# A change to a kernel

A Trainium2 kernel in Tile. Each change is traced through the code before it is run; then its result is given, and at the end why.

## The inputs

From the reference program:

~~~python
D_MODEL = 1024
BATCH = 1
SEQ = 256
DEPTH = 2
GRID_W = 64
CTX_LEN = 256
EPS = 1e-6
N_BRANCH = 3
D_CONV_MIX = D_MODEL
SSD_D_INNER = D_MODEL
SSD_HEADDIM = 64
SSD_HEADS = SSD_D_INNER // SSD_HEADDIM
SSD_GROUPS = 2
SSD_STATE = 128
SSD_CHUNK = 128
XBC_DIM = SSD_D_INNER + 2 * SSD_GROUPS * SSD_STATE
NA_HEADS = 16
NA_HEAD_DIM = 64
NA_WIDTH = NA_HEADS * NA_HEAD_DIM
NA_KH = 8
NA_KW = 16
ROPE_BASE = 10000.0
D_FF = 4 * D_MODEL
IN_SPLITS = (D_CONV_MIX, D_CONV_MIX, D_CONV_MIX, SSD_D_INNER, XBC_DIM, 2 * SSD_HEADS, NA_WIDTH, NA_WIDTH, NA_WIDTH, N_BRANCH * D_MODEL)
IN_COLS = sum(IN_SPLITS)
IN_NAMES = ('conv_b', 'conv_c', 'conv_x', 'ssd_z', 'ssd_xbc', 'ssd_dt', 'na_q', 'na_k', 'na_v', 'gate')
kernel_name = 'hybrid_dit_conv_ssd_na_block'
_first_inputs = setup_inputs
_narrow_inputs = setup_inputs
~~~

The reference program's inputs, by name, type and shape:

~~~text
x: float32 [1, 256, 1024]
c: float32 [1, 1024]
ctx: float32 [1, 256, 1024]
c_ctx: float32 [1024]
w_ada: float32 [2, 1024, 6144]
b_ada: float32 [2, 6144]
norm1_w: float32 [2, 1024]
w_in: float32 [2, 1024, 11808]
conv_mix_w: float32 [2, 3, 1024]
ssd_conv_w: float32 [2, 3, 1536]
ssd_conv_b: float32 [2, 1536]
ssd_a_log: float32 [2, 2, 16]
ssd_dt_bias: float32 [2, 2, 16]
ssd_d: float32 [2, 2, 16]
ssd_norm_w: float32 [2, 1024]
na_rpb: float32 [2, 16, 15, 31]
w_br_conv: float32 [2, 1024, 1024]
w_br_ssd: float32 [2, 1024, 1024]
w_br_na: float32 [2, 1024, 1024]
w_out: float32 [2, 1024, 1024]
norm2_w: float32 [2, 1024]
w_ff1: float32 [2, 1024, 4096]
w_ff2: float32 [2, 4096, 1024]
final_norm_w: float32 [1024]
~~~

## The kernel

This version passes the check below. Parts that the changes do not touch are left out, as marked.

~~~python
import math
from contextlib import ExitStack
import numpy as np
import concourse.bass as bass
import concourse.tile as tile
from concourse import mybir
from concourse.masks import make_identity
F32 = mybir.dt.float32
F32R = mybir.dt.float32r
I32 = mybir.dt.int32
BF16 = mybir.dt.bfloat16
AF = mybir.ActivationFunctionType
ALU = mybir.AluOpType
AX = mybir.AxisListType
PSUM = bass.MemoryType.PSUM
P = 128
DEPTH = 2
D = 1024
KT = D // P
L = 256
CTX = 256
T = L + CTX
H = 16
EPS = 1e-6
FILL = -1.0e30
EB = 3
GRID_W = 64
NA_KH, NA_KW = 8, 16
C_CONVB, C_CONVC, C_CONVX, C_Z, C_XBC, C_DT = 0, 1024, 2048, 3072, 4096, 5632
C_Q, C_K, C_V, C_GATE = 5664, 6688, 7712, 8736
XBC = (8, 9, 0, 1, 2, 3, 4, 5, 6, 7, 10, 11)
NG = 3
FS = 1
FF = 2
AT = ((0, 1, 1), (0, 1, 1))
EACT = (0, 4)
RATE = (0.96, 0.7)
# ... lines 38 to 48 left out
        for _ in range((0, 1, 1, 1, 1, 1, 1, 2)[j]):
# ... lines 50 to 59 left out
ORDER = granule_order()
GIDX = {n: i for i, n in enumerate(ORDER)}
V_BADA, V_N1, V_N2, V_CM, V_SW, V_SB, V_D, V_SN, V_FN, NV = 0, 48, 56, 64, 88, 124, 136, 152, 160, 168
class Fill:
    def __init__(self):
        self.q = []
    def add(self, gen):
        self.q.append(gen)
    def step(self, n=1):
        for _ in range(n):
            while self.q:
                try:
                    next(self.q[0])
                    break
                except StopIteration:
                    self.q.pop(0)
            else:
                return
    def drain(self):
        while self.q:
            self.step()
    def tick(self, rate):
        self.i = getattr(self, "i", 0.0) + rate
        while self.i >= 1.0:
            self.i -= 1.0
            self.step()
def build(tc, xT, cc, crow, vec, dtb, w_ada, w_adt, wg, rpb, rope, tri, out):
    nc = tc.nc
    V, S, G, PE = nc.vector, nc.scalar, nc.gpsimd, nc.tensor
    es = ExitStack()
    mult, add, sub = ALU.mult, ALU.add, ALU.subtract
    def pool(name, bufs=1, **kw):
        return tc.tile_pool(name=name, bufs=bufs, reuse_waits="tile", **kw)
# ... lines 93 to 95 left out
    dp = es.enter_context(tc.tile_pool(name="dp", bufs=1, space=bass.MemoryType.DRAM))
    pm = es.enter_context(tc.tile_pool(name="pm", bufs=4, space=PSUM))
    pq = es.enter_context(tc.tile_pool(name="pq", bufs=4, space=PSUM))
    def act(o, i, f=AF.Copy, **kw):
        return S.activation(o, i, f, **kw)
    def tt(o, a, b, op):
        return V.tensor_tensor(o, a, b, op)
    def stt(o, a, s, b, op0, op1):
        return V.scalar_tensor_tensor(o, a, s, b, op0, op1)
    def bc(ap, n):
        sh = list(ap.shape)
        return ap.unsqueeze(len(sh)).broadcast_to(sh + [n])
    vecs = cp.tile([P, DEPTH, NV], F32, name="vecs")
    nc.scalar.dma_start(vecs, vec)
    cin = cp.tile([P, KT, 2], F32, name="cin")
    nc.sync.dma_start(cin, cc)
    trif = cp.tile([P, 2, P], F32, name="trif")
    nc.gpsimd.dma_start(trif, tri)
    dtbt = cp.tile([P, DEPTH, 64], F32, name="dtbt")
    nc.gpsimd.dma_start(dtbt, dtb)
    ident = cp.tile([P, P], F32, name="ident")
    make_identity(nc, ident)
    ones = cp.tile([P, P], F32, name="ones")
    V.memset(ones, 1.0)
    LE, GE = 0, 1
    gb = cp.tile([P, 1], F32, name="gb")
    RS = 0.5 * math.log(2.0) / 2.0 ** 23
    V.memset(gb, RS * (127.0 - 0.0430) * 2.0 ** 23)
    cw = cp.tile([P, DEPTH, 48], F32, name="cw")
    V.tensor_scalar(cw, vecs[:, :, V_SW:V_SW + 48], 0.5, None, mult)
    dsum = cp.tile([P, DEPTH, 8], F32, name="dsum")
    tt(dsum, vecs[:, :, V_D:V_D + 8], vecs[:, :, V_D + 8:V_D + 16], add)
    def exp_small(pl, tags, o, x):
        sh = list(x.shape)
        k = pl.tile(sh, F32, tag=tags[0], name="ek")
        V.tensor_scalar(k, x, 1.0 / math.log(2.0), 1.5 * 2.0 ** 23, mult, add)
        V.tensor_scalar(k, k, 1.5 * 2.0 ** 23, None, sub)
        r = pl.tile(sh, F32, tag=tags[1], name="er")
        stt(r, k, -0.693359375, x, mult, add)
        stt(r, k, 2.12194440e-4, r, mult, add)
        p = pl.tile(sh, F32, tag=tags[2], name="ep")
        V.tensor_scalar(p, r, 1.0 / 5040, None, mult)
        for n in (720, 120, 24, 6, 2, 1):
            stt(p, p, 1.0 / n, r, add, mult)
        V.tensor_scalar(k, k, 127.0, 2.0 ** 23, add, mult)
        ki = pl.tile(sh, I32, tag=tags[3], name="ei")
        V.tensor_copy(ki, k)
        stt(o, p, 1.0, ki.bitcast(F32), add, mult)
    negA = cp.tile([P, DEPTH, 32], F32, name="negA")
    def neg_a(pl):
        alog = pl.tile([P, DEPTH, 32], F32, tag="nsq", name="alog", bufs=2)
        V.tensor_scalar(alog, dtbt[:, :, 32:64], -87.0, 88.0, ALU.max, ALU.min)
        exp_small(pl, ("ne0", "ne1", "ne2", "ne3"), negA, alog)
        V.tensor_scalar(negA, negA, -1.0, None, mult)
    ct = cp.tile([P, KT, 2], F32, name="ct")
    act(ct, cin, AF.Tanh, scale=0.5)
    ch = cp.tile([P, KT, 2], F32, name="ch")
    V.tensor_scalar(ch, cin, 0.5, None, mult)
    cs = cp.tile([P, KT, 32], F32, name="cs")
    V.memset(cs, 0.0)
    stt(cs[:, :, 0:2], ct, 1.0, ch, add, mult)
    mod = [cp.tile([P, 2, 48], F32, name=f"mod{l}") for l in range(DEPTH)]
    fill = Fill()
    def raw_tile(src):
        r = wp.tile([P, 1024], F32, tag="raw", name="raw", bufs=3)
        nc.sync.dma_start(r, src)
        return r
    def granule(l, name, pl=None):
        r = raw_tile(wg[l, GIDX[name]])
        pl, n = (wp, 2) if pl is None else (pl, NG)
        wh = pl.tile([P, 1024], F32R, tag="wh", name="wh", bufs=n)
        act(wh, r)
        wl = pl.tile([P, 1024], F32R, tag="wl", name="wl", bufs=n)
        tt(wl, r, wh, sub)
        return wh.rearrange("p (k c) -> p k c", k=8), wl.rearrange("p (k c) -> p k c", k=8)
    def products(o, w, src, c0, c1, late_low=False):
        (wh, wl), (xh, xl) = w, src
        terms = [(wh, xh, k) for k in range(8)], [(wh, xl, k) for k in range(8)], [(wl, xh, k) for k in range(8)]
        if late_low:
            terms = terms[0] + terms[2] + terms[1]
        else:
            terms = [t for pair in zip(terms[0], terms[1]) for t in pair] + terms[2]
        for i, (a, b, k) in enumerate(terms):
            PE.matmul(o, a[:, k, :], b[k][:, c0:c1], start=i == 0, stop=i == 23)
    def proj(l, name, src, c0, c1, late_low=False):
        w = granule(l, name)
        ps = pm.tile([P, 512], F32, tag="mm", name="mm")
        o = ps[:, 0:c1 - c0]
        products(o, w, src, c0, c1, late_low)
        return o
    def proj_group(ws, src, segs, use, mid=None):
        for si, seg in enumerate(segs):
            pss = [pm.tile([P, seg[1] - seg[0]], F32, tag="mm", name="mm") for _ in ws]
            (xh, xl), n = src, 0
            for step in range(3):
                for i, w in enumerate(ws):
                    for k in range(8):
                        PE.matmul(pss[i], w[step == 1][:, k, :], (xh, xh, xl)[step][k][:, seg[0]:seg[1]],
                                  start=step == 0 and k == 0, stop=step == 2 and k == 7, skip_group_check=True)
                    if step == 2:
                        use(i, pss[i], seg)
                    if mid is not None:
                        mid(si, step, i)
    def ada(pl):
        ps = pq.tile([P, 512], F32, tag="sm", name="ada")
        for k in range(8):
            for hf in range(2):
                w = pl.tile([P, 1024], F32, tag="ar", name="ar", bufs=12)
# ... lines 204 to 209 left out
        sb = wp.tile([P, 512], F32, tag="ar", name="adas", bufs=2)
        act(sb, ps)
        pt = pq.tile([P, 4, P], F32, tag="sm", name="adat")
        for s in range(4):
            PE.transpose(pt[:, s, :], sb[:, s * P:(s + 1) * P], ident)
        pv = pt.rearrange("p s (b t) -> p s b t", b=4)
        for t in range(2):
            tt(mod[0][:, t, 0:16].rearrange("p (b s) -> p b s", b=4), pv[:, :, :, t].rearrange("p s b -> p b s"),
               vecs[:, 0, V_BADA:V_BADA + 16].rearrange("p (b s) -> p b s", b=4), add)
        yield
    def ada_rows(rows, pl, tag, bufs, jpl, jtag):
        cb = []
        for t in range(2):
            c_ = pl.tile([P, 1024], F32, tag=tag, name="cb", bufs=bufs)
            nc.gpsimd.dma_start(c_, crow[t])
            h_ = wp.tile([P, 1024], F32, tag="ar", name="ch", bufs=2)
            act(h_, c_, AF.Tanh, scale=0.5)
            stt(h_, h_, 1.0, c_, add, mult)
            act(c_, h_, AF.Copy, scale=0.5)
            cb.append(c_)
        yield
        for i in rows:
            l, v = divmod(i + 2, 6)
            nt = 1 if l == 1 and v >= 2 else 2
            acc = cp.tile([P, 2, 8], F32, tag="racc", name="racc")
            for j in range(8):
                w = wp.tile([P, 1024], F32, tag="ar", name="ar", bufs=2)
                nc.sync.dma_start(w, w_adt[i * 8 + j])
                for t in range(nt):
                    o = w if t == nt - 1 else jpl.tile([P, 1024], BF16, tag=jtag, name="aj", bufs=2)
                    V.scalar_tensor_tensor(o, w, 1.0, cb[t], mult, mult, accum_out=acc[:, t, j:j + 1])
                if j == 7:
                    for t in range(nt):
                        tt(mod[l][:, t, v * 8:v * 8 + 8], acc[:, t, :], vecs[:, l, V_BADA + v * 8:V_BADA + v * 8 + 8], add)
                yield
    def run(gen):
        for _ in gen:
            pass
    def rstd_of(pl, acc, n, width):
        m = width // P
        ps = pq.tile([P, m], F32, tag="sm", name="nrm")
        for i in range(m):
            PE.matmul(ps[:, i:i + 1], acc[:, i * P:(i + 1) * P], ones[:, 0:1], start=True, stop=True, skip_group_check=True)
        v = pl.tile([P, m], F32, tag="nv", name="nv")
        V.tensor_scalar(v, ps, 1.0 / n, EPS, mult, add)
        y = pl.tile([P, m], F32, tag="ny", name="ny")
        act(y, v.bitcast(I32), AF.Exp, scale=-RS, bias=gb)
        t = pl.tile([P, m], F32, tag="nt", name="nt")
        for _ in range(2):
            tt(t, v, y, mult)
            stt(t, t, -0.5, y, mult, mult)
            stt(y, t, 1.5, y, add, mult)
        dg = pl.tile([P, m, P], F32, tag="ndg", name="ndg")
        for i in range(m):
            V.tensor_scalar(dg[:, i, :], ident, y[:, i:i + 1], None, mult)
        o = pq.tile([P, width], F32, tag="sm", name="nrb")
        PE.matmul(o, ones, dg.rearrange("p a b -> p (a b)"), start=True, stop=True)
        r = pl.tile([P, width], F32, tag="nr", name="nr")
        act(r, o)
        return r
    def sumsq(pl, acc, h, first):
        if first:
            act(acc, h, AF.Square)
        else:
            s = pl.tile(list(h.shape), F32, tag="nsq", name="nsq", bufs=2)
            act(s, h, AF.Square)
            tt(acc, acc, s, add)
    def norm_acc(pl, t):
        return pl.tile([P, L], F32, tag=f"nacc{t}", name="nacc")
    def norm_stats(pl, tiles, seg):
        acc = norm_acc(pl, seg[2])
        for k in range(8):
            sumsq(pl, acc, tiles[k][:, seg[0]:seg[1]], k == 0)
        return rstd_of(pl, acc, D, L)
    def norm_mod(pl, l, tiles, wv, sc, sh):
        w2 = pl.tile([P, 2, 8], F32, tag="nw", name="nw")
        xh = [xp.tile([P, T], F32R, tag=f"xh{k}", name=f"xh{k}") for k in range(8)]
        xl = [xp.tile([P, T], F32R, tag=f"xl{k}", name=f"xl{k}") for k in range(8)]
        def seg_mod(seg, y):
            c0, c1, t = seg
            stt(w2[:, t, :], mod[l][:, t, sc * 8:sc * 8 + 8], 1.0, vecs[:, l, wv:wv + 8], add, mult)
            t_ = [pl.tile([P, L], F32, tag=f"nt{k}", name="nt") for k in range(8)]
            for k in range(8):
                stt(t_[k], tiles[k][:, c0:c1], w2[:, t, k:k + 1], y, mult, mult)
                act(xh[k][:, c0:c1], t_[k], AF.Identity, bias=mod[l][:, t, sh * 8 + k:sh * 8 + k + 1])
            for k in range(8):
                stt(xl[k][:, c0:c1], t_[k], mod[l][:, t, sh * 8 + k:sh * 8 + k + 1], xh[k][:, c0:c1], add, sub)
        return (xh, xl), seg_mod
    def conv3(o, src, nseq, w0, w1, w2, bias):
        o3 = o.rearrange("p (s t) -> p s t", s=nseq)
        s3 = src.rearrange("p (s t) -> p s t", s=nseq)
        if bias is None:
            act(o, src, AF.Copy, scale=w1)
        else:
            act(o, src, AF.Identity, scale=w1, bias=bias)
        stt(o3[:, :, 1:], s3[:, :, 0:255], w0, o3[:, :, 1:], mult, add)
        stt(o3[:, :, 0:255], s3[:, :, 1:], w2, o3[:, :, 0:255], mult, add)
    def ssd(l, sp, dtr, xs, bcT, full):
        pt = pq.tile([P, 4, P], F32, tag="sm", name="dtt")
        for c in range(4):
            PE.transpose(pt[:, c, :], dtr[:, c * P:(c + 1) * P], ident)
        def small(tag):
            return sp.tile([P, 4, 32], F32, tag=tag, name=tag)
        x = small("dx")
        tt(x, pt[:, :, 0:32], dtbt[:, l, 0:32].unsqueeze(1).broadcast_to([P, 4, 32]), add)
        u = small("du")
        stt(u, x, -1.0, x, mult, ALU.min)
        V.tensor_scalar(u, u, -87.0, None, ALU.max)
        exp_small(sp, ("ds", "dr", "dp", "dz"), u, u)
# ... lines 319 to 327 left out
        for n in (15, 13, 11, 9, 7, 5, 3):
            stt(p, p, 1.0 / n, z, add, mult)
        stt(p, p, 1.0, s, add, mult)
        V.tensor_scalar(p, p, 2.0, None, mult)
        dt = small("dt")
# ... lines 333 to 337 left out
        pa = pq.tile([48, 4, P], F32, tag="sm", name="aT")
# ... lines 339 to 342 left out
        cum = sp.tile([48, 4, P], F32, tag="cum", name="cum")
# ... lines 344 to 348 left out
        off = sp.tile([48, 4, 8], F32, tag="off", name="off")
# ... lines 350 to 361 left out
        cumd = dp.tile([32, 4, P], F32, tag="cumd", name="cumd")
        for d in range(2):
            nc.gpsimd.dma_start(cumd[d * 16:d * 16 + 16], cum[d * 32:d * 32 + 16])
        rest = sp.tile([48, 4, P], F32, tag="E", name="rest", bufs=EB)
        V.memset(rest, 0.0)
        ends = sp.tile([48, 4, 48], F32, tag="ends", name="ends")
# ... lines 368 to 376 left out
        ps = pq.tile([P, 2, 4, 48], F32, tag="sm", name="cumt")
# ... lines 378 to 380 left out
        pe_ = pq.tile([P, 4, 48], F32, tag="sm", name="cume")
        PE.matmul(pe_, ones[0:48, :], ends, start=True, stop=True)
        cumt = sp.tile([P, 4, 32], F32, tag="cumt", name="cumt")
# ... lines 384 to 394 left out
        def behind():
            while late:
                late.pop(0)()
        init = [None, None]
        for seq in (1, 0):
# ... lines 400 to 402 left out
            for c in chunks:
                cols = slice(c * P, (c + 1) * P)
                xt[c] = sp.tile([P, 1024], F32, tag="xt", name="xt", bufs=2)
                for hf in range(2):
                    pt = pq.tile([P, 4, P], F32, tag="sm", name="xtt")
# ... lines 408 to 410 left out
                pt = pq.tile([P, 4, P], F32, tag="sm", name="btt")
                for g in range(2):
                    PE.transpose(pt[:, g, :], bcT[g][:, cols], ident)
                bt[c] = sp.tile([P, 2, P], F32, tag="bt", name="bt", bufs=2)
                act(bt[c], pt[:, 0:2, :])
                if outp:
                    pt = pq.tile([P, 2, P], F32, tag="sm", name="sct")
                    for g in range(2):
                        PE.matmul(pt[:, g, :], bcT[g][:, cols], bcT[2 + g][:, cols], start=True, stop=True)
                    sf[c] = sp.tile([P, 2, 2, P], F32, tag="sf", name="sf", bufs=2)
# ... lines 421 to 424 left out
            for d in range(2):
                order = chunks if d == 0 else chunks[::-1]
                st = init[d]
                for i, c in enumerate(order):
# ... lines 429 to 431 left out
                    xw = sp.tile([P, 1024], F32, tag="xw", name="xw")
                    tt(xw.rearrange("p (h q) -> p h q", h=16), xt[c].rearrange("p (h q) -> p h q", h=16),
                       bc(wS[:, c, d * 16:d * 16 + 16], 64), mult)
                    nst = sp.tile([P, 1024], F32, tag="st", name="st", bufs=4)
# ... lines 436 to 438 left out
                    for g in range(2):
                        ps = pq.tile([P, 512], F32, tag="sm", name="stp")
# ... lines 441 to 451 left out
            for c in chunks:
                cols = slice(c * P, (c + 1) * P)
                dirs = [d for d in range(2) if before[c, d] is not None]
                yo = sp.tile([P, 1024], F32, tag="xw", name="yo")
                for g in range(2):
                    o3 = yo[:, g * 512:g * 512 + 512].rearrange("p (h q) -> p h q", h=8)
                    for n, d in enumerate(dirs):
                        ps = pq.tile([P, 8, 64], F32, tag="sm", name="yop")
# ... lines 460 to 464 left out
                        else:
                            t = sp.tile([P, 8, 64], F32, tag="t1", name="yt")
# ... lines 467 to 469 left out
                for qd in range(4):
                    g = qd // 2
                    hs = [d * 16 + qd * 4 for d in range(2)]
                    t0 = sp.tile([P, 4, P], F32, tag="t0", name="t0", bufs=2)
                    t1 = sp.tile([P, 4, P], F32, tag="t1", name="t1")
                    for d, t in ((0, t0), (1, t1)):
                        E = sp.tile([P, 4, P], F32, tag="E", name="E", bufs=EB)
# ... lines 477 to 489 left out
                    def product(c=c, cols=cols, qd=qd, yo=yo, t0=t0):
                        yp = pq.tile([P, 2, P], F32, tag="sm", name="yp")
# ... lines 492 to 505 left out
    def rope_(ap_, ropet, o, src):
        sh = ap_.tile([P, L], F32, tag="rsh", name="rsh")
        V.stream_shuffle(sh, src, [(i + 16) % 32 for i in range(32)])
        tt(o, src, ropet[:, 0, :], mult)
        tt(sh, sh, ropet[:, 1, :], mult)
        tt(o, o, sh, add)
    def stack_q(ap_, q, w, nb):
        ql = ap_.tile([P, w], F32R, tag="lo", name="ql", bufs=2)
        qs = [ap_.tile([P, w], F32R, tag=f"qs{i}", name="qs", bufs=nb) for i in range(2)]
        for i in range(2):
            own, other = slice(i * 64, i * 64 + 64), slice(64 - i * 64, 128 - i * 64)
            act(qs[i][own], q[own], AF.Copy, scale=0.125)
            stt(ql[own], q[own], 0.125, qs[i][own], mult, sub)
            nc.gpsimd.dma_start(qs[i][other], ql[own])
        return qs
    def stack_k(ap_, k, nb):
        out_ = []
        kh = [ap_.tile([P, T], F32R, tag=f"kh{i}", name="kh", bufs=nb) for i in range(2)]
        kl = [ap_.tile([P, T], F32R, tag=f"kl{i}", name="kl", bufs=nb) for i in range(2)]
        for i in range(2):
            own, other = slice(i * 64, i * 64 + 64), slice(64 - i * 64, 128 - i * 64)
            act(kh[i][own], k[own])
            tt(kl[i][own], k[own], kh[i][own], sub)
            nc.gpsimd.dma_start(kh[i][other], kh[i][own])
            nc.gpsimd.dma_start(kl[i][other], kl[i][own])
        return kh, kl
    pending = []
    def att_tail():
        while pending:
            pending.pop(0)()
    def att_lat(ap_, l, j, qs, ks, vt, bias, yo):
        yp = []
        for hf in range(2):
            PT = []
            for qt in range(2):
                ps = pq.tile([P, T], F32, tag="sm", name="sc")
                for i in range(2):
                    PE.matmul(ps, qs[hf][:, qt * P:(qt + 1) * P], ks[i][hf], start=i == 0, stop=i == 1)
                m = ap_.tile([P, 4], F32, tag="m", name="m", bufs=4)
# ... lines 545 to 547 left out
                pr = ap_.tile([P, T], F32, tag="pr", name="pr", bufs=2)
# ... lines 549 to 552 left out
                def tail(hf=hf, qt=qt, pr=pr, PT=PT):
                    hp, h = slice(hf * 64, hf * 64 + 64), 2 * j + hf
                    if qt == 0:
                        PT.append(ap_.tile([P, 4, L], F32, tag="PT", name="PT", bufs=2))
                    pt = pq.tile([P, 4, P], F32, tag="sm", name="ptt")
# ... lines 558 to 560 left out
                    if qt == 1:
                        if hf == 0:
                            yp.append(pq.tile([P, L], F32, tag="sm", name="pv"))
# ... lines 564 to 570 left out
    def att_ctx(ap_, j, qs, ks, vt, yo):
        yp = []
        for hf in range(2):
            ps = pq.tile([P, 2, CTX], F32, tag="sm", name="scc")
# ... lines 575 to 578 left out
            m = ap_.tile([P, 8], F32, tag="mc", name="mc", bufs=2)
            V.reduce_max(m[:, 0:2], ps, AX.X, negate=True)
            pr = ap_.tile([P, 2, CTX], F32, tag="pr", name="prc", bufs=2)
# ... lines 582 to 586 left out
            def tail(hf=hf, pr=pr):
                hp, h = slice(hf * 64, hf * 64 + 64), 2 * j + hf
                pt = pq.tile([P, 2, CTX], F32, tag="sm", name="ptc")
                for qt in range(2):
                    for kk in range(2):
                        PE.transpose(pt[:, kk, qt * P:(qt + 1) * P], pr[:, qt, kk * P:(kk + 1) * P], ident)
                PT = ap_.tile([P, 2, CTX], F32, tag="PT", name="PTc", bufs=2)
                act(PT, pt)
                if hf == 0:
                    yp.append(pq.tile([P, CTX], F32, tag="sm", name="pvc"))
                for kk in range(2):
                    PE.matmul(yp[0][hp, :], vt[2 + kk][:, h * 64:h * 64 + 64], PT[:, kk, :], start=kk == 0, stop=kk == 1,
                              skip_group_check=True)
                if hf == 1:
                    act(yo[:, L:T], yp[0])
            pending.append(tail)
            yield
    def load_h(hp_, eng, segs):
        h = hp_.tile([P, KT, T], F32, tag="h", name="h")
        for i in segs:
            eng.dma_start(h[:, :, i * L:(i + 1) * L], xT[i])
        return h
    def blocks(h):
        return [h[:, k, :] for k in range(8)]
    BOTH = [(0, L, 0), (L, T, 1)]
    hes, bes = ExitStack(), ExitStack()
    hp_ = hes.enter_context(pool("h0", side="right"))
    bp_ = bes.enter_context(pool("b0", side="right"))
    np_ = bes.enter_context(pool("n0", side="right"))
    h = load_h(hp_, nc.sync, (0,))
    hs = blocks(h)
    def granules(l, names, own=2):
        return [granule(l, n, None if i < own else bp_) for i, n in enumerate(names)]
    FIRST = [("dt", 0)] + [("xbc", j) for j in XBC[:NG - 1]]
    with pool("a0", side="right") as pl:
        g = ada(pl)
        for k in range(8):
            next(g)
            if k == 4:
                stats, acc = {0: norm_stats(np_, hs, BOTH[0])}, None
        ws = granules(0, FIRST)
        run(g)
    nc.sync.dma_start(h[:, :, L:T], xT[1])
    for l in range(DEPTH):
        last = l == DEPTH - 1
        W = L if last else T
        nseq = W // L
        segs = BOTH[:nseq]
        X, seg_mod = norm_mod(np_, l, hs, V_N1, 1, 0)
        seg_mod(BOTH[0], stats[0])
        def context(*at):
            if at == AT[l]:
                seg_mod(BOTH[1], norm_stats(np_, hs, BOTH[1]) if acc is None else rstd_of(np_, acc[1], D, L))
                if l == 0 and ws is not None:
                    neg_a(np_)
        les = ExitStack()
        up = les.enter_context(pool(f"u{l}"))
        yp_ = les.enter_context(pool(f"y{l}"))
        gp_ = les.enter_context(pool(f"g{l}"))
        def utile(w):
            return up.tile([P, w], F32, tag=f"u{w}", name="u", bufs={T: 8 if last else 16, L: 16}[w])
        def ysplit(k, src, scale=None):
            a = yp_.tile([P, W], F32R, tag=f"yh{k}", name="yh")
            b = yp_.tile([P, W], F32R, tag=f"yl{k}", name="yl")
            if scale is None:
                act(a, src)
                tt(b, src, a, sub)
            else:
                act(a, src, AF.Copy, scale=scale)
                stt(b, src, scale, a, mult, sub)
            return a, b
        ses = ExitStack()
        cp_ = ses.enter_context(pool(f"c{l}"))
        def xbc_block(j, ps, pl, seg=None):
            w = W if j >= 10 else T
            if j not in xbc:
                xbc[j] = cp_.tile([P, w], F32, tag=f"bc{j}", name="bc") if j >= 8 else utile(T)
            o = xbc[j]
            if seg is not None:
                w = L
                o = o[:, seg[0]:seg[1]]
            y = np_.tile([P, w], F32, tag=f"nt{j % 8}", name="xy") if seg else pl.tile([P, w], F32, tag="E", name="xy", bufs=EB)
            conv3(y, ps, w // L, cw[:, l, j:j + 1], cw[:, l, 12 + j:13 + j], cw[:, l, 24 + j:25 + j],
                  cw[:, l, 36 + j:37 + j])
            act(o, y, AF.Tanh)
            stt(o, o, 1.0, y, add, mult)
        xbc = {}
        dtr = cp_.tile([P, T], F32, tag="dtr", name="dtr")
        def first(i, ps, seg):
            if i == 0:
                act(dtr[:, seg[0]:seg[1]], ps)
            else:
                xbc_block(XBC[i - 1], ps, None, seg)
# ... lines 680 to 691 left out
        side.add(ssd(l, sp, dtr, xs, [xbc[j] for j in range(8, 12)], not last))
        Y = [], []
        for j in range(8):
            ps = proj(l, ("cc", j), X, 0, W)
            c_ = sp.tile([P, W], F32, tag="E", name="cc", bufs=EB)
# ... lines 697 to 700 left out
            y = sp.tile([P, W], F32, tag="E", name="yc", bufs=EB)
# ... lines 702 to 706 left out
            for part, t in zip(Y, ysplit(j, y)):
                part.append(t)
            side.tick(rate)
            fill.step(1)
        merged = [utile(W) for _ in range(8)]
        def gate(i, j, g=None):
            ps = proj(l, ("gate", i * 8 + j), X, 0, W)
            g = gp_.tile([P, W], F32, tag="gt", name="gt", bufs=2) if g is None else g
            act(g, ps, AF.Tanh, scale=0.5)
            return g
        def gate_br(i, j, Y, g=None):
            g = gate(i, j) if g is None else g
            ps = proj(l, (f"br{i}", j), Y, 0, W)
            if i == 0:
                stt(merged[j], g, 1.0, ps, add, mult)
            else:
                stt(g, g, 1.0, ps, add, mult)
                tt(merged[j], merged[j], g, add)
        for j in range(8):
            gate_br(0, j, Y)
            side.tick(2 * rate)
            fill.step(1)
        side.drain()
        ses.close()
        with pool(f"z{l}") as zp:
            acc = [zp.tile([P, W], F32, tag=f"zacc{g}", name="zacc") for g in range(2)]
            Y = [], []
            for j in range(8):
                ps = proj(l, ("z", j), X, 0, W)
                t = zp.tile([P, W], F32, tag="zt", name="zt", bufs=2)
                act(t, ps, AF.Tanh, scale=0.5)
                stt(t, t, 1.0, ps, add, mult)
                y = xs[j][:, 0:W]
                stt(y, t, 0.5, y, mult, mult)
                g = j // 4
                if j % 4 == 0:
                    act(acc[g], y, AF.Square)
                else:
                    act(t, y, AF.Square)
                    tt(acc[g], acc[g], t, add)
                if j % 4 == 3:
                    r = rstd_of(zp, acc[g], 512, W)
                    for i in range(j - 3, j + 1):
                        yi = xs[i][:, 0:W]
                        stt(yi, yi, vecs[:, l, V_SN + i:V_SN + i + 1], r, mult, mult)
                        for part, p in zip(Y, ysplit(i, yi)):
                            part.append(p)
                fill.step(1)
        aes = ExitStack()
        ap_ = aes.enter_context(pool(f"a{l}"))
        ropet = ap_.tile([P, 2, L], F32, name="ropet")
        nc.gpsimd.dma_start(ropet, rope)
        if not last:
            fill.add(ada_rows(range(3), ap_, "cb", 2, gp_, "gt"))
        vt = [ap_.tile([P, 1024], F32, tag=f"v{t}", name="v") for t in range(4)]
        for qv in range(4):
            pl, tg = ((pm, "mm"), (pq, "sm"))[qv % 2]
            pss = [pl.tile([P, L], F32, tag=tg, name="vps") for _ in range(4)]
            for hf in range(2):
# ... lines 766 to 768 left out
                for t in range(4):
                    o = pss[t]
                    for k4 in range(4):
                        k = hf * 4 + k4
                        ts_ = slice(t * P, (t + 1) * P)
                        PE.matmul(o, X[0][k][:, ts_], wh[:, k4, :], start=k == 0, stop=False)
                        PE.matmul(o, X[0][k][:, ts_], wl[:, k4, :], start=False, stop=False)
                        PE.matmul(o, X[1][k][:, ts_], wh[:, k4, :], start=False, stop=k == 7)
            for t in range(4):
                act(vt[t][:, qv * L:(qv + 1) * L], pss[t])
            fill.step(2)
        yna = []
        att = Fill()
        done = 0
        for j in range(8):
            bias = ap_.tile([P, 2, 384], F32, tag="bias", name="bias", bufs=2)
            nc.gpsimd.dma_start(bias, rpb[l, :, 2 * j:2 * j + 2, :])
            ps = proj(l, ("q", j), X, 0, W)
            q = ap_.tile([P, W], F32, tag="q", name="q")
            rope_(ap_, ropet, q[:, 0:L], ps[:, 0:L])
            if not last:
                act(q[:, L:T], ps[:, L:T])
            att.step(1 if last else 2)
            ps = proj(l, ("k", j), X, 0, T)
            k = ap_.tile([P, T], F32, tag="k", name="k")
            rope_(ap_, ropet, k[:, 0:L], ps[:, 0:L])
            act(k[:, L:T], ps[:, L:T])
            if last:
                att.step(1)
            else:
                att.drain()
            q, k = stack_q(ap_, q, W, 1 + last), stack_k(ap_, k, 1 + last)
            yo = utile(W)
            yna.append(yo)
            att.add(att_lat(ap_, l, j, q, k, vt, bias, yo))
            if not last:
                att.add(att_ctx(ap_, j, q, k, vt, yo))
            for _ in range((0, 1, 1, 1, 1, 1, 1, 2)[j]):
                gate_br(1, done, Y)
                done += 1
                att.step(2)
            fill.step(FS)
        g2 = []
        if last:
            for j in range(8):
                g2.append(gate(2, j, utile(T)[:, 0:W]))
                att.step(1)
        att.drain()
        att_tail()
        Y = [list(t) for t in zip(*[ysplit(k, yna[k]) for k in range(8)])]
        for j in range(8):
            gate_br(2, j, Y, g2[j] if last else None)
            fill.step(1)
        Y = [list(t) for t in zip(*[ysplit(k, merged[k], 0.5) for k in range(8)])]
        fill.drain()
        aes.close()
        if not last:
            hp_ = hes.enter_context(pool("h1", side="right"))
            bp_ = bes.enter_context(pool("b1", side="right"))
            hs = blocks(load_h(hp_, nc.gpsimd, (0, 1)))
        np_ = bes.enter_context(pool(f"n{l + 1}", side="right"))
        def residual(j, ps, v, segs, off=0, acc=None):
            for c0, c1, t in segs:
                stt(hs[j][:, c0:c1], ps[:, c0 - off:c1 - off], mod[l][:, t, v * 8 + j:v * 8 + j + 1], hs[j][:, c0:c1], mult, add)
                if acc is not None:
                    sumsq(np_, acc[t], hs[j][:, c0:c1], j == 0)
        def out_blocks(name, base, Y, v, end):
            group = end and not last
            n = 8 - NG if group else 8
            acc = [norm_acc(np_, t) for _, _, t in segs] if end else None
            for j in range(n):
                residual(j, proj(l, (name, base + j), Y, 0, W), v, segs, 0, acc)
                fill.step(FF)
            y = {}
            if group:
                fill.drain()
                def stats(si, step, i):
                    if si == 1 and step == 0 and i == 1:
                        y[0] = rstd_of(np_, acc[0], D, L)
                proj_group(granules(l, [(name, base + j) for j in range(n, 8)], 0), Y, segs,
                           lambda i, ps, seg: residual(n + i, ps, v, [seg], seg[0], acc), stats)
            elif end:
                y[0] = rstd_of(np_, acc[0], D, L)
            return y, acc
        stats, acc = out_blocks("out", 0, Y, 2, True)
        les.close()
        X, seg_mod = norm_mod(np_, l, hs, V_N2, 4, 3)
        seg_mod(BOTH[0], stats[0])
        with pool(f"f{l}") as fp:
            fh = {}
            def ff1_block(qd, i, ps, c0, c1):
                if i == len(fh[qd][0]):
                    fh[qd][0].append(fp.tile([P, W], F32R, tag=f"fh{i}", name="fh", bufs=2))
                    fh[qd][1].append(fp.tile([P, W], F32R, tag=f"fl{i}", name="fl", bufs=2))
                r = fp.tile([P, c1 - c0], F32, tag="fr", name="fr", bufs=2)
                act(r, ps, AF.Relu)
                t = fp.tile([P, c1 - c0], F32, tag="ft", name="ft", bufs=2)
                tt(t, r, r, mult)
                a = fh[qd][0][i][:, c0:c1]
                act(a, t)
                tt(fh[qd][1][i][:, c0:c1], t, a, sub)
            def ff1(qd, group=False):
                fh[qd] = ([], [])
                n = 0
                if group:
                    n = NG
                    proj_group(granules(l, [("ff1", i) for i in range(NG)]), X, segs,
                               lambda i, ps, seg: ff1_block(qd, i, ps, seg[0], seg[1]), context)
                    fill.add(ada_rows(range(3, 10), bp_, "wl", NG, fp, "fr"))
                for i in range(n, 8):
                    ff1_block(qd, i, proj(l, ("ff1", qd * 8 + i), X, 0, W, late_low=last and qd == 0 and i < 2), 0, W)
                    fill.step(1)
            ff1(0, not last)
            ff1(1)
            for qd in range(4):
                stats, acc = out_blocks("ff2", qd * 8, fh[qd], 5, qd == 3)
                if qd < 2:
                    ff1(qd + 2)
            fill.drain()
    for k in range(8):
        o = np_.tile([P, L], F32, tag=f"nt{k}", name="fo")
        stt(o, hs[k][:, 0:L], vecs[:, 0, V_FN + k:V_FN + k + 1], stats[0], mult, mult)
        nc.sync.dma_start(out[:, k, :], o)
    bes.close()
    hes.close()
    es.close()
def channel_major(v):
    v = np.asarray(v)
    v = v.reshape(v.shape[:-1] + (-1, P))
    return np.moveaxis(v, -1, 0)
def arrange(x, c, ctx, c_ctx, w_ada, b_ada, norm1_w, w_in, conv_mix_w, ssd_conv_w, ssd_conv_b, ssd_a_log, ssd_dt_bias,
            ssd_d, ssd_norm_w, na_rpb, w_br_conv, w_br_ssd, w_br_na, w_out, norm2_w, w_ff1, w_ff2, final_norm_w):
    f = np.float32
    A = np.asarray
    x, c, ctx, c_ctx = A(x), A(c), A(ctx), A(c_ctx)
    xT = np.stack([x[0].T, ctx[0].T]).reshape(2, KT, P, L).transpose(0, 2, 1, 3)
    cc = np.stack([c[0], c_ctx], -1).reshape(KT, P, 2).transpose(1, 0, 2)
    vec = np.zeros((P, DEPTH, NV), f)
    rep = np.repeat(A(ssd_d), 64, axis=-1)
    for l in range(DEPTH):
        cols = [channel_major(v).reshape(P, -1) for v in (
            A(b_ada)[l], A(norm1_w)[l], A(norm2_w)[l], A(conv_mix_w)[l], A(ssd_conv_w)[l], A(ssd_conv_b)[l], rep[l],
            A(ssd_norm_w)[l], A(final_norm_w))]
        vec[:, l, :] = np.concatenate(cols, 1)
    dtb = np.concatenate([A(ssd_dt_bias).reshape(DEPTH, 32), A(ssd_a_log).reshape(DEPTH, 32)], -1)
    dtb = np.broadcast_to(dtb[None], (P, DEPTH, 64))
    w_in = A(w_in)
    wg = np.zeros((DEPTH, len(ORDER), P, 8, P), f)
    start = {"cb": C_CONVB, "cc": C_CONVC, "cx": C_CONVX, "z": C_Z, "xbc": C_XBC, "q": C_Q, "k": C_K, "gate": C_GATE}
    plain = {"br0": A(w_br_conv), "br1": A(w_br_ssd), "br2": A(w_br_na), "out": A(w_out), "ff1": A(w_ff1)}
    ff2 = A(w_ff2)
    for l in range(DEPTH):
        for i, (n, j) in enumerate(ORDER):
            if n == "dt":
                wg[l, i, :, :, 0:32] = w_in[l, :, C_DT:C_DT + 32].reshape(8, P, 32).transpose(1, 0, 2)
            elif n == "v":
                qv, hf = divmod(j, 2)
                b = w_in[l, hf * 512:hf * 512 + 512, C_V + qv * 256:C_V + qv * 256 + 256]
                wg[l, i] = b.reshape(4, P, 256).transpose(1, 0, 2).reshape(P, 8, P)
            else:
                if n == "ff2":
                    q, jj = divmod(j, 8)
                    b = ff2[l, q * 1024:(q + 1) * 1024, jj * P:(jj + 1) * P]
# ... lines 932 to 953 left out
    sgn = np.tile(np.repeat(np.array([-1.0, 1.0], f), 16), 2)
    cos, sin = np.cos(ang).T, np.sin(ang).T * sgn[:, None]
    rope = np.stack([np.tile(m, (2, 1)) for m in (cos, sin)], 1).astype(f)
# ... lines 957 to 963 left out
def kernel(**inputs):
# ... lines 965 to 968 left out
    for name, a in arrange(**inputs).items():
        a = np.ascontiguousarray(a)
        arrays[f"in_{name}_dram"] = a
        args[name] = nc.dram_tensor(f"in_{name}_dram", a.shape, mybir.dt.from_np(a.dtype), kind="ExternalInput").ap()
    args["out"] = nc.dram_tensor("out_0_dram", (P, KT, L), F32, kind="ExternalOutput").ap()
# ... lines 974 to 979 left out
~~~

## The check

Each version is built for the chip and then run in the instruction-level simulator with its race detector on. The run must end, and the outputs must be finite and agree with the reference within bounds. A version can fail by a data race, a semaphore race, a deadlock, NaN or inf, wrong values, a read of memory that it has not written, or a refusal by the build. The simulator fills memory that was never written with NaN and refuses most reads of bytes that still belong to an earlier tile. Tile gives a tile its slot at its first write; tiles of one tag take their slots in the order in which the code first writes them, while other ready work may be reordered; a deadlock over slots is found when the kernel is built. The race detector takes semaphore waits and drains, with what follows from them, as order. Queue order serves between TensorE's matmuls and transposes, except in the row-tile case below; on another engine it does not order a compute instruction's write after an earlier compute instruction's read, whatever the distance. It also counts as data races, when nothing orders them, two engines on one PSUM bank and 32-partition quadrant, reads included; two matmuls from different row tiles of one tiling mode into one bank and quadrant; and two Pool instructions in which different Q7 cores both read or both write the same 16 partitions, the cores being counted from each operand's start partition. A wait on an engine's compute instruction covers its earlier compute instructions. Most reads of SBUF or PSUM bytes last written under another tensor's name are refused, padding included.

## Change 1, to the kernel above

~~~diff
--- before.py
+++ after.py
@@ -143,7 +143,7 @@
         stt(o, p, 1.0, ki.bitcast(F32), add, mult)
     negA = cp.tile([P, DEPTH, 32], F32, name="negA")
     def neg_a(pl):
-        alog = pl.tile([P, DEPTH, 32], F32, tag="nsq", name="alog", bufs=2)
+        alog = pl.tile([P, DEPTH, 32], F32, tag="nsq", name="alog", bufs=3)
         V.tensor_scalar(alog, dtbt[:, :, 32:64], -87.0, 88.0, ALU.max, ALU.min)
         exp_small(pl, ("ne0", "ne1", "ne2", "ne3"), negA, alog)
         V.tensor_scalar(negA, negA, -1.0, None, mult)
@@ -245,52 +245,64 @@
     def run(gen):
         for _ in gen:
             pass
-    def rstd_of(pl, acc, n, width):
+    def rstd_of(pl, parts, n, width):
         m = width // P
         ps = pq.tile([P, m], F32, tag="sm", name="nrm")
         for i in range(m):
-            PE.matmul(ps[:, i:i + 1], acc[:, i * P:(i + 1) * P], ones[:, 0:1], start=True, stop=True, skip_group_check=True)
+            for j, part in enumerate(parts):
+                PE.matmul(ps[:, i:i + 1], part[:, i * P:(i + 1) * P], ones[:, 0:1], start=j == 0, stop=j == len(parts) - 1,
+                          skip_group_check=True)
         v = pl.tile([P, m], F32, tag="nv", name="nv")
         V.tensor_scalar(v, ps, 1.0 / n, EPS, mult, add)
         y = pl.tile([P, m], F32, tag="ny", name="ny")
         act(y, v.bitcast(I32), AF.Exp, scale=-RS, bias=gb)
+        V.tensor_scalar(v, v, -0.5, None, mult)
         t = pl.tile([P, m], F32, tag="nt", name="nt")
         for _ in range(2):
-            tt(t, v, y, mult)
-            stt(t, t, -0.5, y, mult, mult)
-            stt(y, t, 1.5, y, add, mult)
+            for i in range(m):
+                c = slice(i, i + 1)
+                stt(t[:, c], y[:, c], v[:, c], y[:, c], mult, mult)
+            for i in range(m):
+                c = slice(i, i + 1)
+                stt(y[:, c], t[:, c], 1.5, y[:, c], add, mult)
         dg = pl.tile([P, m, P], F32, tag="ndg", name="ndg")
-        for i in range(m):
-            V.tensor_scalar(dg[:, i, :], ident, y[:, i:i + 1], None, mult)
+        tt(dg, ident.unsqueeze(1).broadcast_to([P, m, P]), bc(y, P), mult)
         o = pq.tile([P, width], F32, tag="sm", name="nrb")
         PE.matmul(o, ones, dg.rearrange("p a b -> p (a b)"), start=True, stop=True)
-        r = pl.tile([P, width], F32, tag="nr", name="nr")
-        act(r, o)
-        return r
-    def sumsq(pl, acc, h, first):
-        if first:
-            act(acc, h, AF.Square)
+        return o
+    def sumsq(pl, acc, h, k):
+        if k == 0:
+            act(acc[0], h, AF.Square)
         else:
-            s = pl.tile(list(h.shape), F32, tag="nsq", name="nsq", bufs=2)
+            s = pl.tile(list(h.shape), F32, tag="nsq", name="nsq", bufs=3)
             act(s, h, AF.Square)
-            tt(acc, acc, s, add)
+            if k == 7:
+                acc.append(s)
+            else:
+                tt(acc[0], acc[0], s, add)
     def norm_acc(pl, t):
-        return pl.tile([P, L], F32, tag=f"nacc{t}", name="nacc")
+        return [pl.tile([P, L], F32, tag=f"nacc{t}", name="nacc")]
     def norm_stats(pl, tiles, seg):
         acc = norm_acc(pl, seg[2])
         for k in range(8):
-            sumsq(pl, acc, tiles[k][:, seg[0]:seg[1]], k == 0)
+            sumsq(pl, acc, tiles[k][:, seg[0]:seg[1]], k)
         return rstd_of(pl, acc, D, L)
-    def norm_mod(pl, l, tiles, wv, sc, sh):
-        w2 = pl.tile([P, 2, 8], F32, tag="nw", name="nw")
+    def norm_weight(pl, l, wv, sc, n=2):
+        w2 = pl.tile([P, 2, 8], F32, tag="nw", name="nw", bufs=2)
+        for t in range(n):
+            stt(w2[:, t, :], mod[l][:, t, sc * 8:sc * 8 + 8], 1.0, vecs[:, l, wv:wv + 8], add, mult)
+        return w2
+    def norm_mod(pl, l, tiles, w2, sh):
         xh = [xp.tile([P, T], F32R, tag=f"xh{k}", name=f"xh{k}") for k in range(8)]
         xl = [xp.tile([P, T], F32R, tag=f"xl{k}", name=f"xl{k}") for k in range(8)]
-        def seg_mod(seg, y):
+        def seg_mod(seg, y, pre=None):
             c0, c1, t = seg
-            stt(w2[:, t, :], mod[l][:, t, sc * 8:sc * 8 + 8], 1.0, vecs[:, l, wv:wv + 8], add, mult)
-            t_ = [pl.tile([P, L], F32, tag=f"nt{k}", name="nt") for k in range(8)]
+            t_ = pre or [pl.tile([P, L], F32, tag=f"nt{k}", name="nt") for k in range(8)]
             for k in range(8):
-                stt(t_[k], tiles[k][:, c0:c1], w2[:, t, k:k + 1], y, mult, mult)
+                if pre is None:
+                    stt(t_[k], tiles[k][:, c0:c1], w2[:, t, k:k + 1], y, mult, mult)
+                else:
+                    tt(t_[k], t_[k], y, mult)
                 act(xh[k][:, c0:c1], t_[k], AF.Identity, bias=mod[l][:, t, sh * 8 + k:sh * 8 + k + 1])
             for k in range(8):
                 stt(xl[k][:, c0:c1], t_[k], mod[l][:, t, sh * 8 + k:sh * 8 + k + 1], xh[k][:, c0:c1], add, sub)
@@ -623,7 +635,7 @@
         for k in range(8):
             next(g)
             if k == 4:
-                stats, acc = {0: norm_stats(np_, hs, BOTH[0])}, None
+                stats, acc, pre = {0: norm_stats(np_, hs, BOTH[0])}, None, None
         ws = granules(0, FIRST)
         run(g)
     nc.sync.dma_start(h[:, :, L:T], xT[1])
@@ -632,8 +644,9 @@
         W = L if last else T
         nseq = W // L
         segs = BOTH[:nseq]
-        X, seg_mod = norm_mod(np_, l, hs, V_N1, 1, 0)
-        seg_mod(BOTH[0], stats[0])
+        w2 = norm_weight(np_, l, V_N1, 1) if l == 0 else w2
+        X, seg_mod = norm_mod(np_, l, hs, w2, 0)
+        seg_mod(BOTH[0], stats[0], pre)
         def context(*at):
             if at == AT[l]:
                 seg_mod(BOTH[1], norm_stats(np_, hs, BOTH[1]) if acc is None else rstd_of(np_, acc[1], D, L))
@@ -743,9 +756,10 @@
                     act(acc[g], y, AF.Square)
                 else:
                     act(t, y, AF.Square)
-                    tt(acc[g], acc[g], t, add)
+                    if j % 4 < 3:
+                        tt(acc[g], acc[g], t, add)
                 if j % 4 == 3:
-                    r = rstd_of(zp, acc[g], 512, W)
+                    r = rstd_of(zp, [acc[g], t], 512, W)
                     for i in range(j - 3, j + 1):
                         yi = xs[i][:, 0:W]
                         stt(yi, yi, vecs[:, l, V_SN + i:V_SN + i + 1], r, mult, mult)
@@ -827,33 +841,42 @@
             bp_ = bes.enter_context(pool("b1", side="right"))
             hs = blocks(load_h(hp_, nc.gpsimd, (0, 1)))
         np_ = bes.enter_context(pool(f"n{l + 1}", side="right"))
-        def residual(j, ps, v, segs, off=0, acc=None):
+        def residual(j, ps, v, segs, off=0, end=None):
             for c0, c1, t in segs:
                 stt(hs[j][:, c0:c1], ps[:, c0 - off:c1 - off], mod[l][:, t, v * 8 + j:v * 8 + j + 1], hs[j][:, c0:c1], mult, add)
-                if acc is not None:
-                    sumsq(np_, acc[t], hs[j][:, c0:c1], j == 0)
-        def out_blocks(name, base, Y, v, end):
-            group = end and not last
+                if end is not None:
+                    acc, pre, w = end
+                    sumsq(np_, acc[t], hs[j][:, c0:c1], j)
+                    if t == 0:
+                        act(pre[j], hs[j][:, c0:c1], AF.Copy, scale=w[:, j:j + 1])
+        def out_blocks(name, base, Y, v, w=None):
+            group = w is not None and not last
             n = 8 - NG if group else 8
-            acc = [norm_acc(np_, t) for _, _, t in segs] if end else None
+            end = None
+            if w is not None:
+                end = ([norm_acc(np_, t) for _, _, t in segs], [np_.tile([P, L], F32, tag=f"nt{k}", name="nt") for k in range(8)],
+                       w)
             for j in range(n):
-                residual(j, proj(l, (name, base + j), Y, 0, W), v, segs, 0, acc)
+                residual(j, proj(l, (name, base + j), Y, 0, W), v, segs, 0, end)
                 fill.step(FF)
+            if w is None:
+                return
+            acc, pre, _ = end
+            if not group:
+                return {0: rstd_of(np_, acc[0], D, L)}, acc, pre
+            fill.drain()
             y = {}
-            if group:
-                fill.drain()
-                def stats(si, step, i):
-                    if si == 1 and step == 0 and i == 1:
-                        y[0] = rstd_of(np_, acc[0], D, L)
-                proj_group(granules(l, [(name, base + j) for j in range(n, 8)], 0), Y, segs,
-                           lambda i, ps, seg: residual(n + i, ps, v, [seg], seg[0], acc), stats)
-            elif end:
-                y[0] = rstd_of(np_, acc[0], D, L)
-            return y, acc
-        stats, acc = out_blocks("out", 0, Y, 2, True)
+            def stats(si, step, i):
+                if si == 1 and step == 0 and i == 1:
+                    y[0] = rstd_of(np_, acc[0], D, L)
+            proj_group(granules(l, [(name, base + j) for j in range(n, 8)], 0), Y, segs,
+                       lambda i, ps, seg: residual(n + i, ps, v, [seg], seg[0], end), stats)
+            return y, acc, pre
+        w2 = norm_weight(np_, l, V_N2, 4, nseq)
+        stats, acc, pre = out_blocks("out", 0, Y, 2, w2[:, 0, :])
         les.close()
-        X, seg_mod = norm_mod(np_, l, hs, V_N2, 4, 3)
-        seg_mod(BOTH[0], stats[0])
+        X, seg_mod = norm_mod(np_, l, hs, w2, 3)
+        seg_mod(BOTH[0], stats[0], pre)
         with pool(f"f{l}") as fp:
             fh = {}
             def ff1_block(qd, i, ps, c0, c1):
@@ -881,14 +904,17 @@
             ff1(0, not last)
             ff1(1)
             for qd in range(4):
-                stats, acc = out_blocks("ff2", qd * 8, fh[qd], 5, qd == 3)
+                if qd < 3:
+                    out_blocks("ff2", qd * 8, fh[qd], 5)
+                else:
+                    w2 = None if last else norm_weight(np_, 1, V_N1, 1)
+                    stats, acc, pre = out_blocks("ff2", 24, fh[qd], 5, vecs[:, 0, V_FN:V_FN + 8] if last else w2[:, 0, :])
                 if qd < 2:
                     ff1(qd + 2)
             fill.drain()
     for k in range(8):
-        o = np_.tile([P, L], F32, tag=f"nt{k}", name="fo")
-        stt(o, hs[k][:, 0:L], vecs[:, 0, V_FN + k:V_FN + k + 1], stats[0], mult, mult)
-        nc.sync.dma_start(out[:, k, :], o)
+        tt(pre[k], pre[k], stats[0], mult)
+        nc.sync.dma_start(out[:, k, :], pre[k])
     bes.close()
     hes.close()
     es.close()
~~~

### Trace

1. Diff inventory.
   - `neg_a`: the `nsq` tile `alog` asks for bufs=3.
   - `rstd_of`: takes a list of parts. It accumulates them in PSUM `nrm`, overwrites `v`, runs Newton per column, builds `dg` in one broadcast multiply, and returns PSUM tile `nrb` (pool `pq`, tag `sm`) instead of SBUF `nr`.
   - `sumsq`: the k=7 square is appended to the list; `nsq` bufs=3.
   - `norm_weight`: new, tag `nw` bufs=2. `norm_mod` takes `w2`, and `seg_mod` may take pre-scaled `nt{k}` tiles.
   - Layer start: uses `w2` and `pre`.
   - z branch: the fourth square stays in `zt`.
   - `residual`/`out_blocks`: `end` triple, with ScalarE writing `pre[j]`.
   - ff2 loop and output loop: changed to match.

2. Does the two-part PSUM sum hold? For i=0 the matmuls are j=0 start=True, j=1 start=False stop=True, then i=1 likewise (z: i up to 3). The Trainium skill's PSUM page says a first matmul clears the written bits of the whole bank and quadrants, but not the data. Column i has both its terms before the i+1 start clears anything, so the second term finds its bit set and adds. Column 0 keeps its data after i=1 clears bits. All m columns are written before V reads `ps`.

3. Is every part complete and counted once? k=0 goes to `acc[0]`, k=1..6 are added, k=7 is appended: eight squares. In the group, n=5 and `residual(n + i, ...)` gives j=5,6,7, so the append happens in each segment. `y[0]` is formed at si=1, step 0, i=1, after segment 0's `use(2, ...)`. `acc[1]` gets its second part in segment 1's step 2, and `context` reads it later. In z, j%4=0,1,2 go to `acc[g]` and 3 to `t`. The list `[acc[g], t]` has both at width W.

4. Newton. `v` becomes -0.5v after the activation reads `v.bitcast(I32)`. That is a write by V after a read by ScalarE on one tile, which the framework's tracking orders. `stt(t, y, v, y)` gives -0.5·v·y², and `(t+1.5)*y` matches the former formula. Each column's scalar is a [P,1] SBUF pointer. `y[:, c]` is rewritten in place only after `t[:, c]`, which read it, is complete, since the later op reads `t[:, c]`.

5. `tt(dg, ident.unsqueeze(1).broadcast_to([P, m, P]), bc(y, P), mult)`: dg[p,i,q]=ident[p,q]·y[p,i], as before. Both inputs are SBUF starting at partition 0. `bc` yields [P,m,P]. Source broadcasts of this form already appear with `dtbt`.

6. Is a PSUM `y` legal for its readers? They are `stt(t_[k], tiles, w2 col, y)`, `tt(t_[k], t_[k], y)`, `stt(yi, yi, vecs col, r)` and the output loop. Each has one PSUM tensor input and one SBUF tensor, all on V, with SBUF output. VectorE may take at most one tensor from PSUM. Widths are 256 or 512 fp32, at most one bank. Only V reads that bank after PE's write.

7. Can holding `nrb` exhaust the four `sm` slots?
   - Start: `ada` holds one, `nrm` takes the second, `nrb` the third, `adat` the fourth. `adat` needs no release from `nrb`, so `mod[0]` gets written, `w2` follows, and `seg_mod` releases `nrb`.
   - Group: during `proj_group` the products use `pm`; fill is drained first, and `seg_mod` comes right after the group.
   - Layer 1: `stats[0]` is consumed at the top of the loop, before `context` asks for `nrm` and `nrb`.
   - z: `r` is consumed at once. The queued `ada_rows` writes no PSUM, and side is drained before z.

8. `nsq`, three slots. Hold segment 0's j=7 square in slot 0, then segment 1's j=5 and 6 take 1 and 2. Its j=7 would take slot 0 even under strict rotation. `nrm` for segment 0 was issued at step 0 of that same segment, before the step-2 products, so slot 0 is released without needing the new tile. Segment 1's held square waits for `context`; nothing else in n1 takes `nsq` meanwhile. `neg_a` runs in n0 after `norm_stats`. bufs agree at 3 everywhere.

9. Are the modulation rows written before the moved `norm_weight` calls?
   - Layer 0 N1: `ada` writes `mod[0][:, t, 0:16]` for both t.
   - Layer 0 N2, sc=4: `range(3)` covers v=2,3,4, drained by `fill.drain()` before `aes.close()`.
   - Layer 1 N1, called in ff2 qd=3 of layer 0: `range(3, 10)` starts at l=0 v=5, then l=1 v=0, 1. v=1 finishes at fill step 1+24=25. Steps before qd=3: ff1(0) 5, ff1(1) 8, qd0 16, ff1(2) 8, qd1 16, ff1(3) 8, qd2 16 = 77, beyond all 57. For v<2, nt=2, so t=1 exists.
   - Layer 1 N2: nt is 1 for v=4, and `nseq`=1 limits the write to t=0. `ff1(0, not last)` is no group there, so `w2[:, 1, :]` is never read. This one was the likely NaN source, and the argument `nseq` closes it.

10. `nw`, two slots. n0 holds one, n1 holds layer-0 N2 and then layer-1 N1, n2 one. `context` in layer 1 reads n1's second one, still live. Nothing takes a third.

11. `pre` and the `nt{k}` tags, one slot each. In n1: out's `pre`, then segment 1's `t_`, then ff2 qd=3's `pre`, then layer 1's `t_` and `xy` tiles. Between each allocation and its last read no other `nt{k}` user is issued: `seg_mod(BOTH[0], stats[0], pre)` precedes `context` and `first`. In n2: out's `pre`, then ff2's, which is output. `rstd_of`'s own tag is `nt`, distinct from `nt0`..`nt7`. The activation `AF.Copy, scale=w[:, j:j+1]` has the form `conv3` already uses.

12. Values of `pre`: h·w by ScalarE, then times y, against (h·w)·y before. The final one uses `vecs[:, 0, V_FN + j]`, as before. `pre` is scaled from the final `hs[j]`, since the residual stt precedes it in the same call. The last segment's `pre` exists only for t=0, and BOTH[1] takes the `pre is None` path with w2.

13. Python scoping: `acc, pre, w = end` binds locals in `residual`, and `acc, pre, _ = end` does so in `out_blocks`. `context` sees build's `acc`, assigned from the returned triple. qd<3 returns None and is not unpacked.

14. Space: each n pool gains 1 KiB in `nsq`, loses 1 KiB of `nr`, and gains 64 bytes in `nw`; z loses 2 KiB. Growth is small and no total can be formed. The `pre` tiles use tags that n1 and n2 already had.

15. Lines 680 to 691 and part of the inside of `ada` are hidden; the change does not touch them.

16. Weighing: no failure was followed to its end. The riskiest new access is the PSUM-held `nrb` read by `seg_mod` at the start, while `ada` and `adat` also need `sm` slots; four slots for four tiles closes it. Next is `w2[:, 1, :]` in layer 1, closed by `nseq`. The forecast is a pass, with some residual doubt over slot order and space.

Verdict before the run: it passes the check (chance of passing: 85 in 100).

### Result

The version passed the check.

## Why change 1 passed

A near version read memory that it had not written, or went out of bounds:

~~~text
RuntimeError: Attempt to read data for sbuf tensor mod1_102 (id: 20) accessed memory that's uninitialized
~~~

From that version to this one:

~~~diff
--- before.py
+++ after.py
@@ -288,7 +288,7 @@
             sumsq(pl, acc, tiles[k][:, seg[0]:seg[1]], k)
         return rstd_of(pl, acc, D, L)
-    def norm_weight(pl, l, wv, sc):
+    def norm_weight(pl, l, wv, sc, n=2):
         w2 = pl.tile([P, 2, 8], F32, tag="nw", name="nw", bufs=2)
-        for t in range(2):
+        for t in range(n):
             stt(w2[:, t, :], mod[l][:, t, sc * 8:sc * 8 + 8], 1.0, vecs[:, l, wv:wv + 8], add, mult)
         return w2
@@ -873,5 +873,5 @@
                        lambda i, ps, seg: residual(n + i, ps, v, [seg], seg[0], end), stats)
             return y, acc, pre
-        w2 = norm_weight(np_, l, V_N2, 4)
+        w2 = norm_weight(np_, l, V_N2, 4, nseq)
         stats, acc, pre = out_blocks("out", 0, Y, 2, w2[:, 0, :])
         les.close()
~~~

The easiest place to break was the moved and widened `norm_weight`, which now computes the weights for `n` values of `t` in one call. In layer 1, `ada_rows` sets `nt = 1 if l == 1 and v >= 2 else 2`, so row v=4 of `mod[1]` is written only at t=0. The call `norm_weight(np_, l, V_N2, 4, nseq)` reads exactly that row. With `last` true, W = L and nseq = 1, so `for t in range(n)` stops at t=0.

The near version ran `for t in range(2)` with no count, and so read `mod[l][:, 1, 32:40]`, which nothing had written. Its message names `mod1_102` as uninitialized, and the two versions differ only in that loop bound and the argument. The deciding rule is the checker's refusal of never-written bytes, applied to the number of segments that `ada_rows` writes for that row.

The other calls keep n=2 safely. Layer 0 has t=1 for every row, and v=1 of layer 1 has nt = 2. That last row is ready in time: it finishes at fill step 25, and 77 steps are issued before `qd` reaches 3.

The old `seg_mod` computed `w2[:, t, :]` only for the segment in hand. Layer 1's second norm ran only `BOTH[0]`, which protected the passing kernel.

On a chip. No chip run of this version is shown, and a pass in the simulator leaves that open.

The trace in hindsight. The forecast was right. Step 9 decided it: it found nt=1 for v=4 and named `nseq` as the closing line, and the near run bears this out.

Three statements are off. Step 7 speaks of "the queued `ada_rows`" in z, but none is queued there: `range(3)` is added only after z, and `range(3, 10)` is drained before layer 1 begins; its conclusion on the `sm` slots stands. Step 9 calls it the "likely NaN source"; without `nseq` the run stops on a refused uninitialized read. Step 14 says "z loses 2 KiB"; that holds for layer 0 (512 fp32), while layer 1 has W=256 and loses 1 KiB.

Step 16 ranked the PSUM-held `nrb` above the read that actually failed nearby. Recounted, the 25, 57 and 77 fill steps of step 9 stand. The pass settles the doubts over `sm` slot order and space for this build. Step 15 sets aside the left-out lines.

To carry over. When a per-segment computation is hoisted into one loop over all segments, compare its trip count with what the producer writes for each layer and row, since a producer may skip segments that the old code never read.
